# Feed-forward input chunks: the rounded half and the full-precision half are produced by two engines from the transposed PSUM tiles, with the query GEMM's waits split to match

A Trainium2 kernel in raw Bass, reviewed for correctness before it was run.

## The reference

~~~python
import math
import jax, jax.numpy as jnp
from jax import lax
import numpy as np
D_MODEL = 2048
BATCH = 1
SEQ = 256
DEPTH = 1
ATTN_WIDTH = D_MODEL // 2
CONV_WIDTH = D_MODEL - ATTN_WIDTH
D_MIX = ATTN_WIDTH + CONV_WIDTH
DIFF_HEAD_DIM = 64
N_DIFF_HEADS = ATTN_WIDTH // (2 * DIFF_HEAD_DIM)
CONV_KERNEL = 31
Q_BLOCK = 128
PEER_HEADS = 8
PEER_KEYS = 128
N_EXPERTS = PEER_KEYS * PEER_KEYS
PEER_TOPK = 16
PEER_KEY_DIM = 256
PEER_TOK_BLOCK = 64
EPS = 1e-6
IN_COLS = 3 * ATTN_WIDTH + 2 * CONV_WIDTH
kernel_name = "hybrid_diffattn_conformer_peer_block"
def rms_norm(x, g):
    xf = x.astype(jnp.float32)
    y = xf * lax.rsqrt(jnp.mean(xf * xf, axis=-1, keepdims=True) + EPS)
    return (y * g.astype(jnp.float32)).astype(x.dtype)
def layer_norm(x, g, b):
    xf = x.astype(jnp.float32)
    mu = jnp.mean(xf, axis=-1, keepdims=True)
    var = jnp.mean(jnp.square(xf - mu), axis=-1, keepdims=True)
    y = (xf - mu) * lax.rsqrt(var + EPS)
    return (y * g.astype(jnp.float32) + b.astype(jnp.float32)).astype(x.dtype)
def lambda_init_fn(layer_idx):
    return 0.8 - 0.6 * math.exp(-0.3 * layer_idx)
def alibi_slopes(n_heads):
    return 2.0 ** (-8.0 * (np.arange(n_heads, dtype=np.float32) + 1.0) / n_heads)
def diff_attention(qkv, lq1, lk1, lq2, lk2, g_subln, lambda_init):
    B, S, _ = qkv.shape
    H, Dh = N_DIFF_HEADS, DIFF_HEAD_DIM
    q, k, v = jnp.split(qkv, 3, axis=-1)
    q = q.reshape(B, S, H, 2, Dh).transpose(0, 2, 3, 1, 4)
    k = k.reshape(B, S, H, 2, Dh).transpose(0, 2, 3, 1, 4)
    v = v.reshape(B, S, H, 2 * Dh).transpose(0, 2, 1, 3)
    lam = (jnp.exp(jnp.sum(lq1.astype(jnp.float32) * lk1.astype(jnp.float32)))
           - jnp.exp(jnp.sum(lq2.astype(jnp.float32) * lk2.astype(jnp.float32)))
           + lambda_init)
    slopes = jnp.asarray(alibi_slopes(H))
    scale = 1.0 / math.sqrt(Dh)
    n_blocks = S // Q_BLOCK
    q_blocks = jnp.moveaxis(q.reshape(B, H, 2, n_blocks, Q_BLOCK, Dh), 3, 0)
    starts = jnp.arange(n_blocks, dtype=jnp.int32) * Q_BLOCK
    k_pos = jnp.arange(S, dtype=jnp.int32)
    def block_fn(args):
        qb, start = args
        q_pos = start + jnp.arange(Q_BLOCK, dtype=jnp.int32)
        s = jnp.einsum('bhmqd,bhmkd->bhmqk', qb, k).astype(jnp.float32) * scale
        dist = (q_pos[:, None] - k_pos[None, :])
        bias = -slopes[:, None, None, None] * dist.astype(jnp.float32)
        s = jnp.where(dist >= 0, s + bias, -jnp.inf)
        p = jax.nn.softmax(s, axis=-1)
        a = p[:, :, 0] - lam * p[:, :, 1]
        return jnp.einsum('bhqk,bhkd->bhqd', a.astype(v.dtype), v)
    o = lax.map(block_fn, (q_blocks, starts))
    o = o.transpose(1, 0, 3, 2, 4).reshape(B, S, H, 2 * Dh)
    o = rms_norm(o, g_subln) * (1.0 - lambda_init)
    return o.reshape(B, S, ATTN_WIDTH)
def conformer_conv(glu_in, conv_w, conv_b, ln_g, ln_b):
    a, gate = jnp.split(glu_in, 2, axis=-1)
    u = a * jax.nn.sigmoid(gate)
    y = lax.conv_general_dilated(
        u, conv_w[:, None, :].astype(u.dtype), window_strides=(1,),
        padding=[(CONV_KERNEL - 1, 0)],
        dimension_numbers=('NWC', 'WIO', 'NWC'),
        feature_group_count=CONV_WIDTH)
    y = y + conv_b
    y = layer_norm(y, ln_g, ln_b)
    return jax.nn.silu(y)
def peer_ffn(h, w_q, k1, k2, u_tab, v_tab):
    B, S, D = h.shape
    T = B * S
    half = PEER_KEY_DIM // 2
    q = (h @ w_q).reshape(T, PEER_HEADS, PEER_KEY_DIM)
    hf = h.reshape(T, D)
    nb = T // PEER_TOK_BLOCK
    q_b = q.reshape(nb, PEER_TOK_BLOCK, PEER_HEADS, PEER_KEY_DIM)
    h_b = hf.reshape(nb, PEER_TOK_BLOCK, D)
    def block_fn(args):
        hb, qb = args
        s1 = jnp.einsum('thd,kd->thk', qb[..., :half], k1)
        s2 = jnp.einsum('thd,kd->thk', qb[..., half:], k2)
        v1, i1 = lax.top_k(s1, PEER_TOPK)
        v2, i2 = lax.top_k(s2, PEER_TOPK)
        cand = (v1[..., :, None] + v2[..., None, :]).reshape(
            PEER_TOK_BLOCK, PEER_HEADS, PEER_TOPK * PEER_TOPK)
        cand_idx = (i1[..., :, None] * PEER_KEYS + i2[..., None, :]).reshape(
            PEER_TOK_BLOCK, PEER_HEADS, PEER_TOPK * PEER_TOPK)
        top, pos = lax.top_k(cand, PEER_TOPK)
        idx = jnp.take_along_axis(cand_idx, pos, axis=-1)
        g = jax.nn.softmax(top.astype(jnp.float32), axis=-1)
        u = u_tab[idx]
        vv = v_tab[idx]
        act = jax.nn.gelu(jnp.einsum('thkd,td->thk', u, hb).astype(jnp.float32),
                          approximate=False) * g
        return jnp.einsum('thk,thkd->td', act.astype(vv.dtype), vv)
    out = lax.map(block_fn, (h_b, q_b))
    return out.reshape(B, S, D)
def setup_inputs(seed: int = 0) -> dict:
    key = jax.random.key(seed)
    ks = jax.random.split(key, 24)
    D = D_MODEL
    f32 = jnp.float32
    nrm = lambda k, shape, s: jax.random.normal(k, shape, f32) * s
    gain = lambda k, shape: 1.0 + nrm(k, shape, 0.05)
    return {
        "x": nrm(ks[0], (BATCH, SEQ, D), 1.0),
        "c": nrm(ks[1], (BATCH, D), 1.0),
        "w_ada": nrm(ks[2], (DEPTH, D, 6 * D), 0.2 * D ** -0.5),
        "b_ada": nrm(ks[3], (DEPTH, 6 * D), 0.01),
        "g_pre_mix": gain(ks[4], (DEPTH, D)),
        "g_post_mix": gain(ks[5], (DEPTH, D)),
        "g_pre_ffn": gain(ks[6], (DEPTH, D)),
        "g_post_ffn": gain(ks[7], (DEPTH, D)),
        "w_in": nrm(ks[8], (DEPTH, D, IN_COLS), D ** -0.5),
        "lambda_q1": nrm(ks[9], (DEPTH, DIFF_HEAD_DIM), 0.1),
        "lambda_k1": nrm(ks[10], (DEPTH, DIFF_HEAD_DIM), 0.1),
        "lambda_q2": nrm(ks[11], (DEPTH, DIFF_HEAD_DIM), 0.1),
        "lambda_k2": nrm(ks[12], (DEPTH, DIFF_HEAD_DIM), 0.1),
        "g_subln": gain(ks[13], (DEPTH, 2 * DIFF_HEAD_DIM)),
        "conv_w": nrm(ks[14], (DEPTH, CONV_KERNEL, CONV_WIDTH), CONV_KERNEL ** -0.5),
        "conv_b": nrm(ks[15], (DEPTH, CONV_WIDTH), 0.01),
        "conv_ln_g": gain(ks[16], (DEPTH, CONV_WIDTH)),
        "conv_ln_b": nrm(ks[17], (DEPTH, CONV_WIDTH), 0.01),
        "w_out": nrm(ks[18], (DEPTH, D_MIX, D), D_MIX ** -0.5),
        "peer_wq": nrm(ks[19], (DEPTH, D, PEER_HEADS * PEER_KEY_DIM), D ** -0.5),
        "peer_k1": nrm(ks[20], (DEPTH, PEER_KEYS, PEER_KEY_DIM // 2), (PEER_KEY_DIM // 2) ** -0.5),
        "peer_k2": nrm(ks[21], (DEPTH, PEER_KEYS, PEER_KEY_DIM // 2), (PEER_KEY_DIM // 2) ** -0.5),
        "peer_u": nrm(ks[22], (DEPTH, N_EXPERTS, D), D ** -0.5),
        "peer_v": nrm(ks[23], (DEPTH, N_EXPERTS, D), (PEER_HEADS * PEER_TOPK) ** -0.5),
    }
def reference(x, c, w_ada, b_ada, g_pre_mix, g_post_mix, g_pre_ffn, g_post_ffn,
              w_in, lambda_q1, lambda_k1, lambda_q2, lambda_k2, g_subln,
              conv_w, conv_b, conv_ln_g, conv_ln_b, w_out,
              peer_wq, peer_k1, peer_k2, peer_u, peer_v):
    for l in range(DEPTH):
        lambda_init = lambda_init_fn(l)
        mod = jax.nn.silu(c) @ w_ada[l] + b_ada[l]
        sh_m, sc_m, gt_m, sh_f, sc_f, gt_f = [m[:, None, :] for m in jnp.split(mod, 6, axis=-1)]
        h = rms_norm(x, g_pre_mix[l]) * (1.0 + sc_m) + sh_m
        proj = h @ w_in[l]
        qkv = proj[..., :3 * ATTN_WIDTH]
        glu_in = proj[..., 3 * ATTN_WIDTH:]
        y_attn = diff_attention(qkv, lambda_q1[l], lambda_k1[l], lambda_q2[l], lambda_k2[l],
                                g_subln[l], lambda_init)
        y_conv = conformer_conv(glu_in, conv_w[l], conv_b[l], conv_ln_g[l], conv_ln_b[l])
        mix = jnp.concatenate([y_attn, y_conv], axis=-1) @ w_out[l]
        x = x + gt_m * rms_norm(mix, g_post_mix[l])
        h = rms_norm(x, g_pre_ffn[l]) * (1.0 + sc_f) + sh_f
        ff = peer_ffn(h, peer_wq[l], peer_k1[l], peer_k2[l], peer_u[l], peer_v[l])
        x = x + gt_f * rms_norm(ff, g_post_ffn[l])
    return x
_drawn_inputs = setup_inputs
def setup_inputs(seed=0):
    import zlib
    import numpy as np
    out = dict(_drawn_inputs(seed))
    spreads = {}
    factors = {'g_pre_mix': 3.672,
     'g_post_mix': 4.355,
     'g_post_ffn': 8.0,
     'lambda_q1': 8.0,
     'lambda_k1': 8.0,
     'lambda_k2': 31.777,
     'g_subln': 5.113,
     'conv_b': 8.0,
     'conv_ln_g': 5.733,
     'conv_ln_b': 8.0,
     'lambda_q2': 2.778}
    for name, (base, spread) in spreads.items():
        noise = np.random.default_rng([zlib.crc32(name.encode()), seed]).standard_normal(out[name].shape)
        drawn = base * np.exp(spread * noise) if base else spread * noise
        out[name] = __import__('jax').numpy.asarray(drawn.astype(out[name].dtype))
    for name, factor in factors.items():
        out[name] = (out[name] * factor).astype(out[name].dtype)
    return out
~~~

## The kernel before

This version passed the check below.

Parts that the change does not touch are left out, as marked.

~~~python
from contextlib import ExitStack
import math
import concourse.bass as bass
from concourse import mybir
P = 128
D = 2048
T = 256
TD = 192
TS = T - TD
SLICES = P // TS
KC = D // P
HEADS = 8
HEAD_DIM = 64
TAPS = 31
PAD = TAPS - 1
CONV_CHUNKS = 8
PEER_HEADS = 8
KEYS = 128
TOPK = 16
EPS = 1e-6
LAMBDA_INIT = 0.8 - 0.6 * math.exp(-0.3 * 0)
SCALE = 1.0 / math.sqrt(HEAD_DIM)
SLOPES = [2.0 ** (-8.0 * (h + 1.0) / HEADS) for h in range(HEADS)]
FAR = 1e30
LOWEST = -3e38
RING = 8
UNIT = 1024
UCH = UNIT // P
BLOCKS = D // P
PAIRS = HEADS // 2
QK_BLOCKS = 4
SLOTS = 4
EXPERT_BLOCKS = KEYS
# ... lines 34 to 49 left out
PH_WQ = Phase(None, BLOCKS // 4, 8)
PH_UP = Phase(PH_WQ, EXPERT_BLOCKS // 32, 16)
PH_MID = Phase(PH_UP, EXPERT_BLOCKS // 32, 16, plain=(1, 3, 7, 9, 11, 15))
PH_ROUTE = Phase(PH_MID, EXPERT_BLOCKS // 16, 16)
PH_DOWN = Phase(PH_ROUTE, EXPERT_BLOCKS // 8, 16)
N_A, N_W = 5 * KC, 2 * KC + 6 * PAIRS
W_QKV, W_OUT = KC, KC + 6 * PAIRS
A_GATE, A_FFN = 2 * KC, 3 * KC
MOD_ORDER = list(range(A_GATE))
# ... lines 59 to 61 left out
MOD_GATES = len(MOD_ORDER)
MOD_ORDER += range(A_FFN + PAIRS, N_A)
MOD_AT = {nth: n for n, nth in enumerate(MOD_ORDER)}
GATE_AT = [7, 7] + [min(2 * g + 8, g + 22) for g in range(2, KC)]
MIX_FIRST, MIX_SECOND = (0, 1, 4, 5), (2, 3, 6, 7)
B_UP = PH_UP.block
B_END = B_UP + EXPERT_BLOCKS
GROUPS = EXPERT_BLOCKS // 4
TOKEN_GROUPS = TD // 4
ROWS = PEER_HEADS * TOPK // SLICES
USE_FIRST, MASK_FIRST, PUT_FIRST = (5, 7, 9, 11, 13, 15), (4, 6, 8, 10, 12, 14), (7, 9, 11, 13, 15, 15)
USE, MASK, PUT = (1, 4, 6, 9, 12, 14), (0, 3, 5, 8, 11, 13), (3, 6, 8, 11, 14, 15)
DOTS_MID_FIRST, DOTS_MID = tuple(range(8, 16)), (1, 2, 5, 6, 9, 10, 13, 14)
DOTS_ROUTE_FIRST = DOTS_ROUTE = (0, 1, 3, 4, 5, 6, 8, 9, 11, 12, 13, 14)
N_MID_FIRST, N_MID, N_ROUTE_FIRST, N_ROUTE = (len(h) // 2 for h in (DOTS_MID_FIRST, DOTS_MID, DOTS_ROUTE_FIRST,
                                                                   DOTS_ROUTE))
ROW_MID = N_MID_FIRST
ROW_ROUTE_FIRST = ROW_MID + N_MID * (PH_MID.n - 1)
ROW_ROUTE = ROW_ROUTE_FIRST + N_ROUTE_FIRST
assert ROW_ROUTE + N_ROUTE * (PH_ROUTE.n - 1) == ROWS and N_MID_FIRST % 2 == N_MID % 2 == N_ROUTE_FIRST % 2 == N_ROUTE % 2 == 0
SUMS_FIRST, SUMS_AT = (6, 8, 9, 10, 12, 13, 14, 15), (0, 2, 4, 6, 8, 10, 12, 14)
# ... lines 83 to 85 left out
ALU = mybir.AluOpType
ACT = mybir.ActivationFunctionType
AXX = mybir.AxisListType.X
def build_block(nc, x, c, c_row, w_ada, w_gate_f, b_cols, g_cols, rows, w_front, lambdas, g_subln, conv_w,
                conv_vecs, peer_wq, peer_keys, peer_u, u_rows, peer_v, out):
    with ExitStack() as ctx:
        def sb(name, shape, dt=F32):
            return ctx.enter_context(nc.sbuf_tensor(name, shape, dt))
        def sem(name):
            return ctx.enter_context(nc.semaphore(name))
# ... lines 96 to 109 left out
        mg = region(4096, 2, D)
        h_full = region(4096, KC, T)
        c_all = region(8192, D)
        qT = region(8192, KC, T)
# ... lines 114 to 162 left out
        with nc.sbuf_tensor("raw", [P, RING, UNIT], F32) as raw:
            pass
        w_low = sb("w_low", [P, RING, UNIT], F32R)
        with nc.sbuf_tensor("early", [P, 5 * D], F32) as early:
# ... lines 167 to 169 left out
        a_pair = a2[:, :].rearrange("p (k m t) -> p k m t", m=2, t=T)
        a_hi, a_lo = a_pair[:, :, 0, :], a_pair[:, :, 1, :]
        gel_first_in = early[:, 0:KC * 2 * T].rearrange("p (q t) -> p q t", t=T)[:, KC:KC + 12, TD:T]
        a_down = a2[:, 0:8 * 2 * TD].rearrange("p (b c) -> p b c", c=2 * TD)
# ... lines 174 to 184 left out
        macc = sb("macc", [P, 4, KC])
        modc = sb("modc", [P, 4, KC])
        gsub = sb("gsub", [P, 1])
        x_st = sb("x_st", [P, 2])
# ... lines 189 to 208 left out
        ps = ctx.enter_context(nc.psum_tensor("ps", [P, 8, 512], F32))
        x_saved = nc.dram_tensor("x_saved", (P, 2 * D), F32, kind="Internal").ap()
        gate_saved = nc.dram_tensor("gate_saved", (1, D), F32, kind="Internal").ap()
        gel_saved = nc.dram_tensor("gel_saved", (GROUPS, P, 4 * TD), F32, kind="Internal").ap()
# ... lines 213 to 245 left out
        x2_ready, x2_sq, x2_var, x2_root, x2_diag = (sem("x2_ready"), sem("x2_sq"), sem("x2_var"),
                                                     sem("x2_root"), sem("x2_diag"))
        turned, mod_f, h_hi, h_ready = sem("turned"), sem("mod_f"), sem("h_hi"), sem("h_ready")
        h_put = sem("h_put")
        x2_saved, x2_back = sem("x2_saved"), sem("x2_back")
        gate_f_sum, gate_f_made, gate_f_saved, gate_f_back = (sem("gate_f_sum"), sem("gate_f_made"),
# ... lines 252 to 274 left out
        N_SMALL, N_LATE = 4, 4
# ... lines 276 to 414 left out
        def _(act):
# ... lines 416 to 436 left out
            for b in range(8):
                act.wait_ge(xn_ready, b + 1)
                act.activation(hT[:, 2 * b:2 * b + 2, :].rearrange("p a b -> p (a b)"), ps[:, b, :], ACT.Copy)\
                    .then_inc(xn_put, 1)
            for k in range(KC):
                act.wait_ge(xn_put, k // 2 + 1)
                act.wait_ge(mod_made, k + 1)
                act.activation(hT[:, k, :], hT[:, k, :], ACT.Identity, bias=modc[:, 0, k:k + 1],
                               scale=modc[:, 1, k:k + 1]).then_inc(h_made_first, 1)
            for ch in range(CONV_CHUNKS):
                if ch < 6:
# ... lines 448 to 452 left out
            def put_qk(p, j):
                e = QK_BLOCKS * p + j
                act.wait_ge(w_used, W_QKV + 6 * p + j + 1)
                if p >= 2:
                    act.wait_ge(s_ready, 2 * p - 2)
                act.activation(qk[:, QK_BLOCKS * (p % 2) + j, :], ps[:, e % 2, 0:T], ACT.Copy).then_inc(qk_evac, 1)
            def put_v(p):
                act.wait_ge(w_used, W_QKV + 6 * p + 6)
                if p >= 2:
                    act.wait_ge(o_ready, 2 * p - 2)
                act.activation(v_tok[:, p % 2, :, :].rearrange("p a b -> p (a b)"), ps[:, 4, :], ACT.Copy)\
                    .then_inc(v_evac, 1)
            def exps(h):
                act.wait_ge(neg_max, h + 1)
                for m in range(2):
                    for qb, (a, b) in enumerate(((0, 128), (128, 384))):
                        done = act.activation(probs[:, h % 2, m, a:b], probs[:, h % 2, m, a:b], ACT.Exp,
                                              bias=mx[h % 2][:, 2 * m + qb:2 * m + qb + 1], scale=SCALE,
                                              accum_out=sums[h % 2][:, 2 * m + qb:2 * m + qb + 1])
                done.then_inc(exp_done, 1)
            def put_aT(h):
                act.wait_ge(aT_ready, h + 1)
                if h >= 2:
                    act.wait_ge(o_ready, h - 1)
                act.activation(aT[:, h % 2, :], ps[:, 6, 0:384], ACT.Copy).then_inc(aT_copied, 1)
            def head_squares(h):
                act.wait_ge(o_ready, h + 1)
# ... lines 480 to 486 left out
            def head_norm(p):
# ... lines 488 to 490 left out
                for col in range(4):
                    done = act.activation(o_n[:, col // 2, (col % 2) * P:(col % 2 + 1) * P],
                                          ps[:, 7, col * P:(col + 1) * P], ACT.Copy, scale=o_st[:, col:col + 1])
                done.then_inc(on_ready, 1)
            def put_y(p):
                act.wait_ge(oT_ready, p + 1)
                act.activation(yT[:, 2 * p:2 * p + 2, :].rearrange("p a b -> p (a b)"), ps[:, 6, :], ACT.Copy,
                               scale=gsub[:, 0:1]).then_inc(y_ready, 1)
            act.dma_start(g_row, rows[2, :].partition_broadcast(P)).then_inc(g_row_in, 16)
            for p in range(PAIRS):
# ... lines 501 to 528 left out
            for ch in range(CONV_CHUNKS):
                act.wait_ge(ln_n, 1 + ch // 4)
                act.activation(convT[:, ch, :], convT[:, ch, :], ACT.Silu, bias=conv_v[:, 2, ch:ch + 1],
                               scale=conv_v[:, 1, ch:ch + 1]).then_inc(z_ready, 1)
            head_squares(HEADS - 1)
            head_norm(PAIRS - 1)
# ... lines 535 to 537 left out
            def mix_square(half, n):
                col = 2 * half + n % 2
                act.activation(mix_junk[:, n * 512:(n + 1) * 512], ps[:, (MIX_FIRST, MIX_SECOND)[half][n], :], ACT.Square,
                               accum_out=m_ss[:, n // 2, col:col + 1]).then_inc(mix_sq, 1)
            def mix_squares_first():
# ... lines 543 to 546 left out
                    mix_square(0, n)
            def mix_squares_tile(tt):
                act.wait_ge(mix_sq, 4 + 2 * tt)
                if tt:
                    act.wait_ge(w_used, N_W)
                    act.wait_ge(x2_sq, 2)
                else:
                    act.wait_ge(mix_first, 1)
                mix_square(1, 2 * tt + 1)
                act.wait_ge(mix_gated, 4 + 2 * tt + 1)
                mix_square(1, 2 * tt)
            def mix_root(tt):
                act.wait_ge(m_var, tt + 1)
                act.activation(m_st[:, tt:tt + 1], m_st[:, tt:tt + 1], ACT.Sqrt).then_inc(m_root, 1)
            def hi(ph, j, i):
                if j in ph.plain:
                    return
                s, h = ph.s + j, ph.nth(j)
                if j % 2 == 0:
                    act.wait_ge(landed[s // 2 % 4], at(i, 16 * ph.blocks // 4, 16 * (s // 8 + 1)))
                if h >= 2 or i is not None:
                    act.wait_ge(hi_used, ph.count(j, i, 2))
                    act.wait_ge(lo_ready, ph.count(j, i, 2))
                act.activation(w_hi[:, h % 2, :], raw[:, s % RING, :], ACT.Copy).then_inc(hi_ready, 1)
            def wq_hi(u):
                hi(PH_WQ, u % PH_WQ.per, u // PH_WQ.per or None)
            mix_squares_first()
            def x2_squares(n):
                act.wait_ge(x2_ready, n + 1)
                act.wait_ge(mix_sq, 6 + n // 2 * 2)
                if n >= 2:
                    act.wait_ge(x2_sq, n - 1)
                act.activation(mix_junk[:, (n % 2) * UNIT:(n % 2 + 1) * UNIT], x_tok[:, n // 2, (n % 2) * UNIT:(n % 2 + 1) * UNIT], ACT.Square,
                               accum_out=x2_ss[:, n // 2, n % 2:n % 2 + 1]).then_inc(x2_sq, 1)
            def x2_sqrt(tt):
                act.wait_ge(x2_var, tt + 1)
                act.activation(x2_st[:, tt:tt + 1], x2_st[:, tt:tt + 1], ACT.Sqrt).then_inc(x2_root, 1)
            mix_squares_tile(0)
            mix_root(0)
            x2_squares(0)
            x2_squares(1)
            x2_sqrt(0)
            wq_hi(0)
            wq_hi(1)
            mix_squares_tile(1)
            mix_root(1)
            x2_squares(2)
            x2_squares(3)
            x2_sqrt(1)
            act.dma_start(x_saved, x_tok.rearrange("p a b -> p (a b)")).then_inc(x2_saved, 16)
            act.wait_ge(w_used, N_W)
            act.wait_ge(mod_used, N_A)
            act.wait_ge(mod_f, 1)
            def turned_chunk(k):
                return ps[:, MIX_FIRST[k % 4], 0:T]
            def high_chunk(k):
                act.wait_ge(turned, k + 1)
                act.activation(h_full[:, k, :], turned_chunk(k), ACT.Identity, bias=modc[:, 2, k:k + 1],
                               scale=modc[:, 3, k:k + 1]).then_inc(h_put, 1)
                act.wait_ge(h_put, k + 1)
                act.activation(a_hi[:, k, :], h_full[:, k, :], ACT.Copy).then_inc(h_hi, 1)
            high_chunk(0)
            high_chunk(1)
            for u in range(2, KC):
                high_chunk(u)
                wq_hi(u)
            def put_q(blk):
                bank = (MIX_SECOND + MIX_FIRST)[blk // 2]
                act.activation(qT[:, blk, :], ps[:, bank, (blk % 2) * T:(blk % 2 + 1) * T], ACT.Copy)\
                    .then_inc(gemm_evac, 1)
            def copy_scores(k):
                n = (0, 1, 4, 5, 2, 3, 6, 7)[k]
                act.wait_ge(sc_ready, k + 1)
                act.activation(s_all[:, 2 * n:2 * n + 2, :],
                               ps[:, MIX_SECOND[k % 4], :].rearrange("p (a b) -> p a b", a=2), ACT.Copy)\
                    .then_inc(sc_copied, 1)
            act.activation(ident_r[:, :], ident[:, :], ACT.Copy).then_inc(ident_put, 1)
            wq_hi(KC)
            act.wait_ge(split_used, KC)
            for u in range(KC + 1, 2 * KC):
                wq_hi(u)
                if u < KC + 9:
                    put_q(u - KC - 1)
                if u >= 2 * KC - 4:
                    copy_scores(u - 2 * KC + 4)
            for j in range(2):
                hi(PH_UP, j, None)
            act.wait_ge(split_used, 2 * KC)
            for blk in range(8, BLOCKS):
                put_q(blk)
            def whole(b0, i, per):
                act.wait_ge(split_used, at(i, 2 * per, 2 * b0 + 2))
            def put_low(b0, i, per):
                act.wait_ge(split_used, at(i, 2 * per, 2 * b0 + 2))
                act.activation(low[:, :], ps[:, b0 % 2, TD:2 * TD], ACT.Copy).then_inc(low_put, 1)
            def gelu(b0, i, per):
                b = b0 - B_UP
                act.wait_ge(summed, at(i, per, b + 1))
                if b % 2 == 0 and (b >= 4 or i is not None):
                    act.wait_ge(gel_out[b // 2 % 2], at(i, 4 * per, 16 * (b // 4)))
                act.activation(stage[:, b % 4, :], ps[:, b0 % 2, 0:TD], ACT.Gelu).then_inc(gemm_evac, 1)
            def save_pair(b, i, per):
                act.wait_ge(gemm_evac, at(i, per, B_UP + b + 1))
                half = b // 2 % 2
                cols = slice(half * 2 * TD, (half + 1) * 2 * TD)
                dst = gel_saved[b // 4, :, cols] if i is None else \
                    gel_saved[bass.ds(i * (per // 4) + b // 4, 1), :, cols].rearrange("o p n -> (o p) n")
                act.dma_start(dst, stage[:, 2 * half:2 * half + 2, :].rearrange("p a t -> p (a t)"))\
                    .then_inc(gel_out[half], 16)
            def put_weights(g, i):
                act.wait_ge(oh_used, at(i, 6, g + 1))
                act.activation(routed_by_token[:, bass.ds(at(i, 24, 4 * g), 4), :],
                               ps[:, 2 + g % 6, :].rearrange("p (a b) -> p a b", a=4), ACT.Copy).then_inc(w_evac, 1)
            def route(j, i, put_at):
                for g in range(6):
                    if put_at[g] == j:
                        put_weights(g, i)
            def up_unit(ph, j, i, first=False):
# ... lines 665 to 674 left out
            for j in range(PH_UP.per):
# ... lines 676 to 680 left out
                if j == 6:
                    for n in range(2):
                        act.activation(h_twice[:, :, n * TS:(n + 1) * TS], h_full[:, :, TD:T], ACT.Copy)\
                            .then_inc(twice_made, 1)
                if j == 11:
                    act.wait_ge(gate_f_made, 4)
                    act.dma_start(gate_saved, gate_row[0:1, :]).then_inc(gate_f_saved, 16)
                if j == 14:
                    for g in range(4):
                        act.wait_ge(h_turned, g + 1)
                        act.activation(h_tok[:, g * 512:(g + 1) * 512], ps[:, 4 + g, :], ACT.Copy)\
                            .then_inc(h_tok_made, 1)
            with act.Fori(1, PH_UP.n) as i:
# ... lines 694 to 725 left out
            def high_group(g, i, made):
                act.wait_ge(at_made, made)
                b = 4 * (g % 2)
                act.activation(a_down[:, b:b + 4, P:P + TD], routed_v[:, bass.ds(at(i, 8, 4 * g), 4), :], ACT.Copy)\
                    .then_inc(at_hi, 1)
            def down(i, last=False):
# ... lines 732 to 751 left out
            def put_second(b):
                act.wait_ge(split_used, PH_DOWN.s_end - 1 + b // 6)
                act.activation(f_second[:, (b - 4) * 512:(b - 3) * 512], ps[:, b, :], ACT.Copy).then_inc(f_put_act, 1)
            def f_squares(tt, g):
                if tt:
# ... lines 757 to 778 left out
        def _(pe):
# ... lines 780 to 783 left out
            def product(ph, n, i, ahead=None):
# ... lines 785 to 789 left out
                for half in range(2):
# ... lines 791 to 795 left out
                    if j in ph.plain:
                        for k in range(UCH):
                            kc = half * UCH + k
                            done = pe.matmul(ps[:, b % 2, 0:TD], raw[:, s % RING, k * P:(k + 1) * P],
                                             h_full[:, kc, 0:TD], start=False, stop=False, skip_group_check=True)
                        done.then_inc(split_used, 1)
                        continue
# ... lines 803 to 810 left out
                    for k in range(UCH):
                        kc = half * UCH + k
                        done = pe.matmul(ps[:, b % 2, 0:TD], w_low[:, s % RING, k * P:(k + 1) * P], a_hi[:, kc, 0:TD],
                                         start=False, stop=False, skip_group_check=True)
                    done.then_inc(split_used, 1)
# ... lines 816 to 932 left out
            def mix_step(half, j, banks=range(4)):
                n = W_OUT + 8 * half + j
                pe.wait_ge(*w_arrived(n))
                for k in range(2):
                    place = 2 * j + k
                    if 6 <= place < 14:
                        pe.wait_ge(z_ready, place - 5)
                    else:
                        pe.wait_ge(y_ready, j + 1 if j < 3 else PAIRS)
                    for bank in banks:
                        tt, cols = bank // 2, k * UNIT + (bank % 2) * 512
                        done = pe.matmul(ps[:, (MIX_FIRST, MIX_SECOND)[half][bank], :],
                                         mixed(place)[:, tt * P:(tt + 1) * P], w_slots[n % SLOTS][:, cols:cols + 512],
                                         start=place == 0, stop=place == KC - 1, skip_group_check=True)
                if 3 in banks:
                    done.then_inc(w_used, 1)
                elif j == 7:
                    done.then_inc(mix_first, 1)
            pe.wait_ge(qk_evac, QK_BLOCKS * PAIRS)
            pe.wait_ge(v_evac, PAIRS)
            mix_step(0, 0)
            turn_probs(HEADS - 2)
            pe.wait_ge(s_read, HEADS)
            over_channels(0)
            mix_step(0, 1)
            values(HEADS - 2)
            turn_probs(HEADS - 1)
            over_channels(1)
            mix_step(0, 2)
            values(HEADS - 1)
            mix_step(0, 3)
            mix_step(0, 4)
            turn_heads(PAIRS - 1)
            mix_step(0, 5)
            mix_step(0, 6)
            pe.wait_ge(mod_used, MOD_GATES)
            pe.wait_ge(ln_var, 1)
            pe.wait_ge(y_ready, PAIRS)
            for g in range(4):
                done = pe.matmul(ps[:, MIX_SECOND[g], :], ones[:, :], acc_gate[:, g * 512:(g + 1) * 512],
                                 start=True, stop=True)
            done.then_inc(gate_sum_ready, 1)
            mix_step(0, 7)
            pe.wait_ge(gate_made, 4)
            for j in range(5):
                mix_step(1, j)
            for j in range(5, 8):
                mix_step(1, j, (0, 1))
            for j in range(5, 8):
                mix_step(1, j, (2, 3))
            def turned_chunk(k):
                return ps[:, MIX_FIRST[k % 4], 0:T]
            def turn_x2(k, tt):
                return pe.matmul(turned_chunk(k)[:, tt * P:(tt + 1) * P], x_tok[:, tt, k * P:(k + 1) * P],
                                 diag[:, tt, :], start=True, stop=True)
            def query_blocks(u):
                k, banks = u % KC, (MIX_SECOND, MIX_FIRST)[u // KC]
                def part(blk, w, a, m):
                    return pe.matmul(ps[:, banks[blk // 2], (blk % 2) * T:(blk % 2 + 1) * T],
                                     w[:, blk * P:(blk + 1) * P], a[:, k, :],
                                     start=k == 0 and m == 0 and blk % 2 == 0, stop=k == KC - 1 and m == 2,
                                     skip_group_check=True)
                pe.wait_ge(hi_ready, u + 1)
                for blk in range(8):
                    part(blk, w_hi[:, u % 2], a_hi, 0)
                    done = part(blk, w_hi[:, u % 2], a_lo, 1)
                done.then_inc(hi_used, 1)
                pe.wait_ge(lo_ready, u + 1)
                for blk in range(8):
                    done = part(blk, w_low[:, u % RING], a_hi, 2)
                done.then_inc(split_used, 1)
            pe.wait_ge(mix_sq, 4)
            pe.wait_ge(mix_gated, 4)
            pe.wait_ge(x2_diag, 1)
            for k in range(4):
                turn_x2(k, 0)
            pe.wait_ge(x2_diag, 2)
            turn_x2(0, 1).then_inc(turned, 1)
            turn_x2(1, 1).then_inc(turned, 1)
            pe.wait_ge(mix_sq, 8)
            pe.wait_ge(mix_gated, 8)
            for k in range(KC):
                if k + 2 < 4:
                    turn_x2(k + 2, 1).then_inc(turned, 1)
                elif k + 2 < KC:
                    pe.wait_ge(h_put, k - 1)
                    turn_x2(k + 2, 0)
                    turn_x2(k + 2, 1).then_inc(turned, 1)
                pe.wait_ge(h_ready, k + 1)
                query_blocks(k)
            def expert_scores(k):
                n = (0, 1, 4, 5, 2, 3, 6, 7)[k]
                for j in range(4):
                    r, half = 2 * n + j // 2, j % 2
                    tt, h = 1 - r // 8, r % 8
                    done = pe.matmul(ps[:, MIX_SECOND[k % 4], j * KEYS:(j + 1) * KEYS],
                                     qT[:, 2 * h + half, tt * P:(tt + 1) * P], keysT[:, half, :],
                                     start=True, stop=True)
                done.then_inc(sc_ready, 1)
            for u in range(KC, 2 * KC):
                query_blocks(u)
                if u == 2 * KC - 6:
                    pe.wait_ge(gemm_evac, 8)
                    pe.wait_ge(late_in, 16 * N_LATE)
                    for k in range(4):
                        expert_scores(k)
            def ahead_up(u, i):
                if u == 6:
                    pe.wait_ge(sc_copied, 8)
                    pe.wait_ge(ada_used, 2 * KC)
                    for g in range(4):
                        done = pe.matmul(ps[:, 4 + g, :], ones[:, :], acc_last[:, g * 512:(g + 1) * 512], start=True,
                                         stop=True)
                    done.then_inc(gate_f_sum, 1)
                if u == 12:
                    pe.wait_ge(twice_made, 2)
                    for g in range(4):
                        pe.wait_ge(gate_f_made, g + 1)
                        for kc in range(4):
                            done = pe.transpose(ps[:, 4 + g, kc * P:(kc + 1) * P], h_twice[:, 4 * g + kc, :], ident[:, :])
                        done.then_inc(h_turned, 1)
            pe.wait_ge(ident_put, 1)
            for n in range(PH_UP.blocks):
                product(PH_UP, n, None, ahead=ahead_up)
                if n == 0:
                    pe.wait_ge(gemm_evac, BLOCKS)
                    pe.wait_ge(sc_copied, 4)
                    for k in range(4, 8):
                        expert_scores(k)
            with pe.Fori(1, PH_UP.n) as i:
                for n in range(PH_UP.blocks):
                    product(PH_UP, n, i)
            for n in range(PH_MID.blocks):
                product(PH_MID, n, None)
            with pe.Fori(1, PH_MID.n) as i:
                for n in range(PH_MID.blocks):
                    product(PH_MID, n, i)
            def weights(g, i):
                pe.wait_ge(oh_ready, at(i, 6, g + 1))
                if i is not None:
                    pe.wait_ge(w_evac, at(i, 6, g - 5))
                for t in range(4):
                    done = pe.matmul(ps[:, 2 + g, t * P:(t + 1) * P], masks[:, 1, t, :], masks[:, 0, t, :], start=True,
                                     stop=True)
                done.then_inc(oh_used, 1)
            def turn_choice():
# ... lines 1079 to 1100 left out
            def down(i):
                for j in range(PH_DOWN.per):
                    blk = j // 2
                    if j % 8 == 0:
                        pe.wait_ge(at_lo, at(i, 2, j // 8 + 1))
                    pe.wait_ge(hi_ready, PH_DOWN.count(j, i))
                    first, low, second = (a_down[:, blk, P:2 * P], a_down[:, blk, 0:P], a_down[:, blk, 2 * P:3 * P])
                    high, lower = w_hi[:, j % 2], w_low[:, j % RING]
                    for m, (tt, a, w) in enumerate(((0, first, high), (0, low, high), (1, second, high),
# ... lines 1110 to 1113 left out
                        for n in range(2):
                            done = pe.matmul(ps[:, 4 * tt + 2 * (j % 2) + n, :], a, w[:, n * 512:(n + 1) * 512],
                                             start=i is None and blk == 0 and m in (0, 2), stop=False,
                                             skip_group_check=True)
                    done.then_inc(split_used, 1)
# ... lines 1119 to 1136 left out
        def _(dve):
# ... lines 1138 to 1227 left out
            for k in range(KC):
# ... lines 1229 to 1240 left out
                dve.wait_ge(mod_used, 2 * k + 1)
                dve.tensor_scalar(modc[:, 0, k:k + 1], macc[:, 0, k:k + 1], b_col[:, 0, k:k + 1], None, ALU.add)
                dve.wait_ge(mod_used, 2 * k + 2)
                dve.tensor_scalar(modc[:, 1, k:k + 1], macc[:, 1, k:k + 1], b_col[:, 1, k:k + 1],
                                  g_col[:, 0, k:k + 1], ALU.add, ALU.mult).then_inc(mod_made, 1)
            def conv_taps(a, b):
# ... lines 1247 to 1363 left out
            def gate_mix(half, n):
                cols = slice(half * UNIT + n % 2 * 512, half * UNIT + (n % 2 + 1) * 512)
                dve.tensor_tensor(mg[:, n // 2, cols], ps[:, (MIX_FIRST, MIX_SECOND)[half][n], :], gate_row[:, cols],
                                  ALU.mult).then_inc(mix_gated, 1)
            dve.wait_ge(w_used, W_OUT + 8)
            for n in range(4):
                if n >= 2:
                    dve.wait_ge(mix_sq, n - 1)
                gate_mix(0, n)
            column_sums(22, 2 * KC - 1)
            def gate_tile(tt):
                if tt:
                    dve.wait_ge(w_used, N_W)
                else:
                    dve.wait_ge(mix_first, 1)
                gate_mix(1, 2 * tt)
                dve.wait_ge(mix_sq, 4 + 2 * tt + 1)
                gate_mix(1, 2 * tt + 1)
            def mod_columns():
                dve.wait_ge(mod_used, N_A)
                dve.tensor_tensor(modc[:, 2, :], macc[:, 2, :], b_col[:, 2, :], ALU.add)
                link(dve.tensor_tensor(modc[:, 3, :], macc[:, 3, :], b_col[:, 3, :], ALU.add))
                dve.tensor_tensor(modc[:, 3, :], modc[:, 3, :], g_col[:, 1, :], ALU.mult).then_inc(mod_f, 1)
            def wq_lo(u):
                lo(PH_WQ, u % PH_WQ.per, u // PH_WQ.per or None)
            def variance(st, done):
                dve.tensor_scalar(st, st, 1.0 / D, EPS, ALU.mult, ALU.add).then_inc(done, 1)
            def mix_scale(tt):
                dve.wait_ge(mix_sq, 6 + 2 * tt)
                link(dve.tensor_reduce(m_st[:, tt:tt + 1], m_ss[:, tt, :], AXX, ALU.add))
                variance(m_st[:, tt:tt + 1], m_var)
                dve.wait_ge(m_root, tt + 1)
                link(dve.reciprocal(m_st[:, tt:tt + 1], m_st[:, tt:tt + 1]))
                dve.wait_ge(mix_gated, 6 + 2 * tt)
            def residual(n):
                tt, half = n // 2, slice((n % 2) * UNIT, (n % 2 + 1) * UNIT)
                dve.scalar_tensor_tensor(x_tok[:, tt, half], mg[:, tt, half], m_st[:, tt:tt + 1],
                                         x_tok[:, tt, half], ALU.mult, ALU.add).then_inc(x2_ready, 1)
            def x2_variance(tt):
                dve.wait_ge(x2_sq, 2 * tt + 2)
                link(dve.tensor_tensor(x2_st[:, tt:tt + 1], x2_ss[:, tt, 0:1], x2_ss[:, tt, 1:2], ALU.add))
                variance(x2_st[:, tt:tt + 1], x2_var)
            def x2_diagonal(tt):
                dve.wait_ge(x2_root, tt + 1)
                link(dve.reciprocal(x2_st[:, tt:tt + 1], x2_st[:, tt:tt + 1]))
                dve.tensor_scalar(diag[:, tt, :], ident[:, :], x2_st[:, tt:tt + 1], None, ALU.mult)\
                    .then_inc(x2_diag, 1)
            gate_tile(0)
            mix_scale(0)
            residual(0)
            residual(1)
            column_sums(2 * KC - 1, 2 * KC)
            x2_variance(0)
            x2_diagonal(0)
            mod_columns()
            gate_tile(1)
            mix_scale(1)
            residual(2)
            residual(3)
            x2_variance(1)
            x2_diagonal(1)
            wq_lo(0)
            def low_chunk(k):
                dve.wait_ge(h_put, k + 1)
                dve.wait_ge(h_hi, k + 1)
                dve.tensor_tensor(a_lo[:, k, :], h_full[:, k, :], a_hi[:, k, :].bitcast(F32), ALU.subtract)\
                    .then_inc(h_ready, 1)
            low_chunk(0)
            low_chunk(1)
            wq_lo(1)
            for u in range(2, KC):
                low_chunk(u)
                wq_lo(u)
                if u >= 4:
                    gate_f_step(u - 4)
            for u in range(KC, 2 * KC):
                wq_lo(u)
                gate_f_step(u - 4)
            def experts(ph, q, i, base, row0):
                r = at(i, 2, q + row0)
                j0 = q * (ph.per // 2)
                step = [0]
                def chain(ins, before_max=False):
                    step[0] += 1
                    ins.then_inc(vec, 1)
                    dve.wait_ge(vec, at(i, 2 * CHAIN_STEPS, base + q * CHAIN_STEPS + step[0]))
                    if before_max:
                        dve.memset(tiny[:, 7:8], 0.0)
                early = ph is PH_UP and i is None and q == 0
                second = ph is PH_UP and i is None and q == 1
                def lo_first(n):
                    if not early:
                        lo(ph, j0 + n, i)
                if early:
                    dve.wait_ge(x2_saved, 16)
                    for n in range(4):
                        lo(PH_UP, n, None)
                        gate_f_step(2 * KC - 4 + n)
                lo_first(0)
                dve.wait_ge(sc_copied, 4 if early else 8)
                chain(dve.tensor_copy(st.rearrange("p a b -> p (a b)"),
                                      s_all[:, bass.ds(r, 1), :].rearrange("p o n -> p (o n)")), True)
                for half in range(2):
                    d = dve.max(v16[:, half, 0:8], st[:, half, :])
                chain(d, True)
                lo_first(1)
                if second:
                    gate_row_out()
                for half in range(2):
                    dve.max_index(ix16[:, half, 0:8], v16[:, half, 0:8], st[:, half, :])
                    d = dve.match_replace(st2[:, half, :], v16[:, half, 0:8], st[:, half, :], LOWEST)
                chain(d, True)
                lo_first(2)
                for half in range(2):
                    d = dve.max(v16[:, half, 8:16], st2[:, half, :])
                chain(d, True)
                for half in range(2):
                    dve.max_index(ix16[:, half, 8:16], v16[:, half, 8:16], st2[:, half, :])
                lo_first(3)
                chain(dve.tensor_tensor(cand, v16[:, 0, :].unsqueeze(2).to_broadcast([P, TOPK, TOPK]),
                                        v16[:, 1, None, :].to_broadcast([P, TOPK, TOPK]), ALU.add), True)
# ... lines 1485 to 1632 left out
CHAIN_STEPS = 14
def kernel(x, c, w_ada, b_ada, g_pre_mix, g_post_mix, g_pre_ffn, g_post_ffn, w_in, lambda_q1, lambda_k1,
# ... lines 1635 to 1683 left out
    aps = {n: nc.dram_tensor("in_" + n, a.shape, mybir.dt.from_np(a.dtype), kind="ExternalInput").ap()
           for n, a in arrays.items()}
    out = nc.dram_tensor("out_0", (T, D), F32, kind="ExternalOutput").ap()
# ... lines 1687 to 1690 left out
~~~

## The change

The change shortens the path from each transposed chunk of the normalised activations to the first query-projection matmuls. ScalarE now writes the F32R high part `a_hi` straight from PSUM with the modulation scale and bias applied, while VectorE computes the full fp32 `h_full` from the same chunk and then the low part `a_lo`. TensorE starts the `w_hi` by `a_hi` products as soon as `h_hi` is reached, and waits for `h_ready` only before the `a_lo` products. Reuse of a transpose bank is held back by both `h_put` and `h_hi`.

~~~diff
--- before.py
+++ after.py
@@ -600,12 +600,10 @@
             def turned_chunk(k):
                 return ps[:, MIX_FIRST[k % 4], 0:T]
             def high_chunk(k):
                 act.wait_ge(turned, k + 1)
-                act.activation(h_full[:, k, :], turned_chunk(k), ACT.Identity, bias=modc[:, 2, k:k + 1],
-                               scale=modc[:, 3, k:k + 1]).then_inc(h_put, 1)
-                act.wait_ge(h_put, k + 1)
-                act.activation(a_hi[:, k, :], h_full[:, k, :], ACT.Copy).then_inc(h_hi, 1)
+                act.activation(a_hi[:, k, :], turned_chunk(k), ACT.Identity, bias=modc[:, 2, k:k + 1],
+                               scale=modc[:, 3, k:k + 1]).then_inc(h_hi, 1)
             high_chunk(0)
             high_chunk(1)
             for u in range(2, KC):
                 high_chunk(u)
@@ -992,10 +990,13 @@
                                      w[:, blk * P:(blk + 1) * P], a[:, k, :],
                                      start=k == 0 and m == 0 and blk % 2 == 0, stop=k == KC - 1 and m == 2,
                                      skip_group_check=True)
                 pe.wait_ge(hi_ready, u + 1)
+                pe.wait_ge(h_hi, k + 1)
                 for blk in range(8):
                     part(blk, w_hi[:, u % 2], a_hi, 0)
+                pe.wait_ge(h_ready, k + 1)
+                for blk in range(8):
                     done = part(blk, w_hi[:, u % 2], a_lo, 1)
                 done.then_inc(hi_used, 1)
                 pe.wait_ge(lo_ready, u + 1)
                 for blk in range(8):
@@ -1015,11 +1016,11 @@
                 if k + 2 < 4:
                     turn_x2(k + 2, 1).then_inc(turned, 1)
                 elif k + 2 < KC:
                     pe.wait_ge(h_put, k - 1)
+                    pe.wait_ge(h_hi, k - 1)
                     turn_x2(k + 2, 0)
                     turn_x2(k + 2, 1).then_inc(turned, 1)
-                pe.wait_ge(h_ready, k + 1)
                 query_blocks(k)
             def expert_scores(k):
                 n = (0, 1, 4, 5, 2, 3, 6, 7)[k]
                 for j in range(4):
@@ -1423,8 +1424,11 @@
             x2_variance(1)
             x2_diagonal(1)
             wq_lo(0)
             def low_chunk(k):
+                dve.wait_ge(turned, k + 1)
+                dve.tensor_scalar(h_full[:, k, :], ps[:, MIX_FIRST[k % 4], 0:T], modc[:, 3, k:k + 1],
+                                  modc[:, 2, k:k + 1], ALU.mult, ALU.add).then_inc(h_put, 1)
                 dve.wait_ge(h_put, k + 1)
                 dve.wait_ge(h_hi, k + 1)
                 dve.tensor_tensor(a_lo[:, k, :], h_full[:, k, :], a_hi[:, k, :].bitcast(F32), ALU.subtract)\
                     .then_inc(h_ready, 1)
~~~

## The check

The check is the build for the chip, then a run in the instruction-level simulator with its race detector on. The run must end, and the outputs must be finite and agree with the reference within bounds. The ways it can end:

A. it passes
B. a data race: two accesses to the same memory (SBUF, PSUM or DRAM) that nothing orders, a PSUM bank conflict among them
C. a semaphore race: a wait that different increments can meet, or an increment or clear that is not ordered with a wait and can change what the wait sees
D. deadlock or hang: instructions wait on each other for ever, whether the build finds the cycle, the simulator stops, or the run times out
E. NaN or inf turns up in an output or on the way
F. wrong values: finite, but they differ from the reference by more than the check allows
G. a read of memory that was never written or still holds another tile's data, or an access out of bounds
H. the build refuses the kernel: no space, an operand or instruction that the hardware rules do not allow, or a check of the builder such as low-precision accumulation
I. the chip stops the program with an error

## The review, before the run

**PSUM banks of the transposed chunks (highest risk).**
- TensorE writes chunk k to `ps[:, MIX_FIRST[k % 4], 0:T]`, which is bank 0, 1, 4 or 5, on all 128 partitions and 256 columns.
- Before the change only ScalarE read that bank; VectorE worked from `h_full` and `a_hi` in SBUF.
- Now ScalarE reads it in `act.activation(a_hi[:, k, :], turned_chunk(k), ACT.Identity, ...)`.
- VectorE also reads it in `dve.tensor_scalar(h_full[:, k, :], ps[:, MIX_FIRST[k % 4], 0:T], ...)`.
- Both reads are released by the same event: `act.wait_ge(turned, k + 1)` and `dve.wait_ge(turned, k + 1)`.
- VectorE's `dve.wait_ge(h_hi, k + 1)` comes after its PSUM read, so it orders only the subtraction. ScalarE no longer waits on `h_put`.
- Nothing therefore orders the two reads, for any of the 16 chunks.

The Trainium skill's PSUM page says two engines on one bank and quadrant collide even when both only read. Here all four quadrants are shared.

The older code respects this rule. `gate_mix` and `mix_square` only read the mix banks, yet `gate_tile` and `mix_squares_tile` take the two banks of a tile in opposite orders. They hand them over with `dve.wait_ge(mix_sq, 4 + 2 * tt + 1)` and `act.wait_ge(mix_gated, 4 + 2 * tt + 1)`. Those waits guard no visible write, only reader against reader. `low_chunk` has no such handover.

Typical timing may keep the reads apart, since VectorE often still has `wq_lo` to finish. That is not an ordering. Moving `dve.wait_ge(h_hi, k + 1)` above the `tensor_scalar` would supply one.

**Bank reuse by TensorE.** Chunk k+2 overwrites the bank of chunk k-2. `pe.wait_ge(h_put, k - 1)` and `pe.wait_ge(h_hi, k - 1)` cover both readers of chunks 0 to k-2. Query blocks from u = 16 write `MIX_FIRST` only after `h_ready` reached 16, which implies all 16 `h_put` and `h_hi`. Safe.

**Semaphore counts.** `turned`, `h_put`, `h_hi` and `h_ready` each gain 16. `h_put` moved wholly from ScalarE to VectorE, so it still has one source. In the second pass `k = u % KC`, so every such wait is already met. Safe.

**Deadlock.** `turned` reaches 4 by the k = 1 step. From k = 2 the transposes' own waits need only chunk k-2. `wq_hi(u)` needs `hi_used` and `lo_ready` from u-2, and `low_chunk(u)` needs nothing later than chunk u. No cycle found.

**Accumulation.** Splitting the block loop runs m = 0 for all eight blocks, then m = 1. The start flag on each even block at k = 0 clears its bank before the odd block first writes, and no start follows. Sums are kept.

**SBUF hazards.**
- `h_full` shares its region with `mg`. VectorE both reads `mg` in `residual` and now writes `h_full`, after `x2_diag` has gone through TensorE to `turned`.
- `modc` rows 2 and 3 are written by VectorE in `mod_columns`, before that same chain, so the new scalar reads are ordered.
- ScalarE reads `h_full` later for `h_twice`, after `lo_ready` waits that follow every `low_chunk`.
- TensorE's plain products read it after `h_ready`.
- The RAW from `h_full` to the subtraction is covered by `dve.wait_ge(h_put, k + 1)`.

**Numerics and operands.** Multiply-then-add on VectorE may differ in the last bit from ScalarE's affine. `a_lo` is taken from VectorE's own `h_full`, so `a_hi + a_lo` still represents that value. There is one PSUM tensor input, two fp32 pointer scalars and an SBUF output, with matching shapes.

**Least trust:** the first new line pair in `low_chunk` against `high_chunk`, on banks 0, 1, 4 and 5.

Chances: A 13%, B 79%, C 2%, D 2%, E 0.5%, F 1.5%, G 0.5%, H 1%, I 0.5%.

Forecast: B

## The result

The version failed with a data race.

~~~text
PsumBankConflict: PSUM bank conflict (core 0): Activation READ(ps) and the earlier DVE READ(ps) both use PSUM bank 0, partitions 0-31, and nothing orders them: the earlier instruction is DVE instruction #600 and engine Activation is only synchronized with DVE instructions through #598. Two engines may not access one 2048-byte PSUM bank within the same 32-partition quadrant at the same time, reads included and whether or not their bytes overlap (here partitions 0-127 on DVE and 0-127 on Activation): the bank is one single-ported RAM per partition and the hardware does not arbitrate. On trn2 the NEFF runs to completion and NRT reports TRAINIUM_NC_ERROR_TYPE_PSUM_COLLISION (NRT_EXEC_COMPLETED_WITH_ERR, code 1004), a colliding read can return corrupted data and a colliding Activation or DVE write is mostly dropped; measured for every pairing of a PE write, an Activation read or write and a DVE read or write in one block, clean across quadrants and across banks. Order the two with a semaphore wait, or put them on different banks. (neuron-cc's scheduler fences such pairs, in a pass concourse does not run; Tile serializes the accesses to each PSUM bank.)
Prior Instruction I-8904 : DVE TensorScalarPtr wait:S[turned]>=1 out=[dt.float32@big_set+4096:[[30720, 128], [1, 256]]] in=[dt.float32@ps_set:[[4096, 128], [1, 256]], dt.float32@modc_set+48:[[64, 128], [1, 1]], dt.float32@modc_set+32:[[64, 128], [1, 1]]] op0=AluOpType.mult reverse0=False op1=AluOpType.add reverse1=False apply_transpose=False is_tensor_scalar_addr=False is_scalar_tensor_tensor=False is_tensor_tensor_scan=False negate_second_output=False  update:S[h_put]++1
Current Instruction I-1761 : ACT Activation wait:S[turned]>=1 out=[dt.float32r@a2_set:[[8192, 128], [1, 256]]] in=[dt.float32@ps_set:[[4096, 128], [1, 256]], dt.float32@modc_set+32:[[64, 128], [1, 1]], dt.float32@modc_set+48:[[64, 128], [1, 1]], 0] func=ActivationFunctionType.Identity  update:S[h_hi]++1
~~~

## The repair

A later version passed the same check. Against the failing version:

~~~diff
--- before.py
+++ after.py
@@ -1011,19 +1011,18 @@
             turn_x2(0, 1).then_inc(turned, 1)
             turn_x2(1, 1).then_inc(turned, 1)
             pe.wait_ge(mix_sq, 8)
             pe.wait_ge(mix_gated, 8)
             for k in range(KC):
                 if k + 2 < 4:
                     turn_x2(k + 2, 1).then_inc(turned, 1)
                 elif k + 2 < KC:
                     pe.wait_ge(h_put, k - 1)
-                    pe.wait_ge(h_hi, k - 1)
                     turn_x2(k + 2, 0)
                     turn_x2(k + 2, 1).then_inc(turned, 1)
                 query_blocks(k)
             def expert_scores(k):
                 n = (0, 1, 4, 5, 2, 3, 6, 7)[k]
                 for j in range(4):
                     r, half = 2 * n + j // 2, j % 2
                     tt, h = 1 - r // 8, r % 8
                     done = pe.matmul(ps[:, MIX_SECOND[k % 4], j * KEYS:(j + 1) * KEYS],
@@ -1419,23 +1418,22 @@
             mod_columns()
             gate_tile(1)
             mix_scale(1)
             residual(2)
             residual(3)
             x2_variance(1)
             x2_diagonal(1)
             wq_lo(0)
             def low_chunk(k):
-                dve.wait_ge(turned, k + 1)
+                dve.wait_ge(h_hi, k + 1)
                 dve.tensor_scalar(h_full[:, k, :], ps[:, MIX_FIRST[k % 4], 0:T], modc[:, 3, k:k + 1],
                                   modc[:, 2, k:k + 1], ALU.mult, ALU.add).then_inc(h_put, 1)
                 dve.wait_ge(h_put, k + 1)
-                dve.wait_ge(h_hi, k + 1)
                 dve.tensor_tensor(a_lo[:, k, :], h_full[:, k, :], a_hi[:, k, :].bitcast(F32), ALU.subtract)\
                     .then_inc(h_ready, 1)
             low_chunk(0)
             low_chunk(1)
             wq_lo(1)
             for u in range(2, KC):
                 low_chunk(u)
                 wq_lo(u)
                 if u >= 4:
~~~

## Which parts matter

Each of these was run through the same check:

- only the part of the repair at lines 1020 to 1020 (from `pe.wait_ge(h_hi, k - 1)`) of the failing version: failed with a data race, as before
- only the part of the repair at lines 1428 to 1428 (from `dve.wait_ge(turned, k + 1)`) of the failing version: passed the check
- only the part of the repair at lines 1432 to 1432 (from `dve.wait_ge(h_hi, k + 1)`) of the failing version: failed with a data race, as before

## Why

**The fault.** Each transposed chunk lies in one PSUM bank, `ps[:, MIX_FIRST[k % 4], 0:T]`. Before the change only ScalarE read it, and VectorE worked from `h_full` and `a_hi` in SBUF. The change gave the bank two readers:

- ScalarE, in `act.activation(a_hi[:, k, :], turned_chunk(k), ACT.Identity, ...)`, released by `act.wait_ge(turned, k + 1)`.
- VectorE, in `dve.tensor_scalar(h_full[:, k, :], ps[:, MIX_FIRST[k % 4], 0:T], ...)`, released by `dve.wait_ge(turned, k + 1)`.

Both wait for the same transposes and neither waits for the other before its PSUM read. VectorE's `dve.wait_ge(h_hi, k + 1)` stands after its PSUM read, so it orders only the subtraction. ScalarE's activation has no wait on `h_put`, which VectorE now increments, so nothing orders VectorE's read before ScalarE's read of the same chunk.

**How the message arises.** Both reported instructions carry `wait:S[turned]>=1`. With a wait of `k + 1` that is k = 0, and `MIX_FIRST[0]` is 0, the reported bank. VectorE's read updates `h_put`, ScalarE's updates `h_hi`.

The simulator took VectorE's read first, as DVE instruction #600. ScalarE's known synchronisation reached only #598, so its read was unordered with #600. Both cover partitions 0-127, hence all four quadrants. The same two lines run for all 16 chunks; the report shows the first.

**The repair.** The runs of parts decide it. Replacing `dve.wait_ge(turned, k + 1)` by `dve.wait_ge(h_hi, k + 1)` passes alone. `h_hi` is incremented by ScalarE's activation itself, so VectorE's read starts only after ScalarE's read of chunk k is complete. The wait on `turned` is not lost: ScalarE met `turned >= k + 1` before that activation, so `h_hi >= k + 1` implies it. This is a cure and not a silencing, because the two reads now have a fixed order.

The other two parts do nothing for the race, and each failed alone as before:

- With the moved wait in place, deleting the later `dve.wait_ge(h_hi, k + 1)` only drops a wait that is already met; without it, the deletion would also leave VectorE's read of `a_hi` with no wait on ScalarE's write.
- Deleting `pe.wait_ge(h_hi, k - 1)` is a tidy-up. After the repair `h_put >= k - 1` implies `h_hi >= k - 1`. Even in the failing version `query_blocks(k - 2)` had already waited for `h_hi` and `h_ready` at `k - 1` before TensorE reused that bank.

The repair gives up the overlap of the two PSUM reads. It keeps the early start of the `a_hi` products, since TensorE still waits for `h_ready` only before the `a_lo` products.

**Not settled.** What DVE instruction #598 is cannot be counted from the printed lines. The opposite order, with ScalarE waiting on `h_put` before its read, would also separate the readers (not run). No timings are shown, so the cost of the order is unknown.

## On a chip

It can do harm on a chip: the Trainium skill's PSUM page reports that a ScalarE read and a VectorE read of one bank and quadrant, run as overlapping streams, raised `PSUM_COLLISION` on every execute, with colliding reads mostly returning wrong data. Here that could put wrong values into `a_hi` or `h_full` and end the run with code 1004. Whether these two reads overlap in time on a chip in this kernel is not shown.

## The review in hindsight

The review was right. The deciding step was to list the engines that touch each transpose bank and find two readers released by one event: "Both reads are released by the same event". It then checked where the only cross-engine wait stands: it "comes after its PSUM read, so it orders only the subtraction". It did not dismiss the pair for being two reads.

Comparing with `gate_tile` and `mix_squares_tile` helped, because there the kernel already hands banks between the same two readers by semaphore. The proposed cure, moving `dve.wait_ge(h_hi, k + 1)` above the `tensor_scalar`, is in substance the part of the repair that passed alone.

One remark was weaker: "Typical timing may keep the reads apart, since VectorE often still has `wq_lo` to finish". In the report VectorE's read of chunk 0 is the earlier one, so that picture does not fit the first chunk. The review did not rest its forecast on it.

On bank reuse it credited the two explicit TensorE waits. The earlier `query_blocks(k - 2)` waits already gave that order, so the explicit `h_hi` wait that the repair drops was not needed.

## What to carry to other kernels

When a change makes a second engine read a PSUM tile that one engine read before, treat the two readers as a hazard: on trn2 reads of one bank and quadrant by two engines must be ordered. A common producer's semaphore releases both readers and orders neither against the other. Look for a wait by one reader on the other's completion, and check that it stands before the PSUM access and not merely before a later use of the result. Such a wait can replace the producer's wait when the first reader has already met it.
